# A change to a kernel

A Trainium2 kernel in raw Bass. Each change is traced through the code before it is run; then its result is given, and at the end why.

## The inputs

From the reference program:

~~~python
D_MODEL = 1024
BATCH = 1
SEQ = 256
DEPTH = 2
N_A_LAYERS = DEPTH // 2
N_B_LAYERS = DEPTH - N_A_LAYERS
HG_HEADS = 8
HG_DK = D_MODEL // HG_HEADS
HG_DV = D_MODEL // HG_HEADS
HG_CHUNK = 32
SW_Q_HEADS = 16
SW_KV_HEADS = 4
SW_HEAD_DIM = D_MODEL // SW_Q_HEADS
SW_GROUP = SW_Q_HEADS // SW_KV_HEADS
SW_WINDOW = 128
ROPE_THETA = 500000.0
ROPE_DIMS = SW_HEAD_DIM // 4
PEER_HEADS = 8
PEER_NKEYS = 128
PEER_EXPERTS = PEER_NKEYS * PEER_NKEYS
PEER_QDIM = 256
PEER_HALF = PEER_QDIM // 2
PEER_TOPK = 16
PEER_TOKEN_BLOCK = 128
DN_ALPHA = (2.0 * DEPTH) ** 0.25
DN_BETA = (8.0 * DEPTH) ** -0.25
LN_EPS = 1e-5
RMS_EPS = 1e-6
kernel_name = "yoco_hgrn2_swa_sink_peer_deepnorm"
F32 = jnp.float32
_drawn_inputs = setup_inputs
def setup_inputs(seed: int = 0) -> dict:
    key = jax.random.key(seed)
    ks = jax.random.split(key, 20)
    D = D_MODEL
    HGW = HG_HEADS * HG_DK
    nrm = jax.random.normal
    x = nrm(ks[0], (BATCH, SEQ, D), F32)
    positions = (jnp.arange(SEQ, dtype=jnp.int32)[None, :]
                 + jax.random.randint(ks[1], (BATCH, 1), 0, SEQ, dtype=jnp.int32))
    col_scale = jnp.concatenate([jnp.ones((2 * HGW,), F32), DN_BETA * jnp.ones((HGW,), F32),
                                 jnp.ones((HGW,), F32)]) * (D ** -0.5)
    hg_w_in = nrm(ks[2], (N_A_LAYERS, D, 4 * HGW), F32) * col_scale
    hg_lb = 0.1 * nrm(ks[3], (N_A_LAYERS + 1, HGW), F32)
    hg_norm_w = 1.0 + 0.02 * nrm(ks[4], (N_A_LAYERS, HG_HEADS * HG_DV), F32)
    hg_w_o = nrm(ks[5], (N_A_LAYERS, HG_HEADS * HG_DV, D), F32) * ((HG_HEADS * HG_DV) ** -0.5) * DN_BETA
    sw_w_q = nrm(ks[6], (N_B_LAYERS, D, SW_Q_HEADS * SW_HEAD_DIM), F32) * (D ** -0.5)
    sw_sinks = 0.5 * nrm(ks[7], (N_B_LAYERS, SW_Q_HEADS), F32)
    sw_w_o = nrm(ks[8], (N_B_LAYERS, SW_Q_HEADS * SW_HEAD_DIM, D), F32) * ((SW_Q_HEADS * SW_HEAD_DIM) ** -0.5) * DN_BETA
    kvw = SW_KV_HEADS * SW_HEAD_DIM
    w_kv = jnp.concatenate([nrm(ks[9], (D, kvw), F32) * (D ** -0.5),
                            nrm(ks[10], (D, kvw), F32) * (D ** -0.5) * DN_BETA], axis=1)
    peer_w_q = nrm(ks[11], (DEPTH, D, PEER_HEADS * PEER_QDIM), F32) * (D ** -0.5)
    peer_sub_keys = nrm(ks[12], (DEPTH, PEER_HEADS, 2, PEER_NKEYS, PEER_HALF), F32) * (PEER_HALF ** -0.5)
    peer_u = nrm(ks[13], (DEPTH, PEER_EXPERTS, D), F32) * (D ** -0.5)
    peer_v = nrm(ks[14], (DEPTH, PEER_EXPERTS, D), F32) * DN_BETA
    ln_mix_g = 1.0 + 0.02 * nrm(ks[15], (DEPTH, D), F32)
    ln_mix_b = 0.02 * nrm(ks[16], (DEPTH, D), F32)
    ln_ffn_g = 1.0 + 0.02 * nrm(ks[17], (DEPTH, D), F32)
    ln_ffn_b = 0.02 * nrm(ks[18], (DEPTH, D), F32)
    return {"x": x, "positions": positions, "hg_w_in": hg_w_in, "hg_lb": hg_lb,
            "hg_norm_w": hg_norm_w, "hg_w_o": hg_w_o, "sw_w_q": sw_w_q, "sw_sinks": sw_sinks,
            "sw_w_o": sw_w_o, "w_kv": w_kv, "peer_w_q": peer_w_q, "peer_sub_keys": peer_sub_keys,
            "peer_u": peer_u, "peer_v": peer_v, "ln_mix_g": ln_mix_g, "ln_mix_b": ln_mix_b,
            "ln_ffn_g": ln_ffn_g, "ln_ffn_b": ln_ffn_b}
def setup_inputs(seed=0):
    import zlib
    import numpy as np
    out = dict(_drawn_inputs(seed))
    spreads = {}
    factors = {'hg_lb': 2.963, 'sw_sinks': 29.238}
    for name, (base, spread) in spreads.items():
        noise = np.random.default_rng([zlib.crc32(name.encode()), seed]).standard_normal(out[name].shape)
        drawn = base * np.exp(spread * noise) if base else spread * noise
        out[name] = __import__('jax').numpy.asarray(drawn.astype(out[name].dtype))
    for name, factor in factors.items():
        out[name] = (out[name] * factor).astype(out[name].dtype)
    return out
~~~

## The kernel

This version passes the check below. Parts that the changes do not touch are left out, as marked.

~~~python
from contextlib import ExitStack
import numpy as np
import concourse.bass as bass
from concourse import mybir
F32 = mybir.dt.float32
F32R = mybir.dt.float32r
BF16 = mybir.dt.bfloat16
I32 = mybir.dt.int32
U32 = mybir.dt.uint32
ALU = mybir.AluOpType
ACT = mybir.ActivationFunctionType
AX = mybir.AxisListType.X
P = 128
D = 1024
SEQ = 256
TB = SEQ // P
DC = D // P
HEADS = 8
CHUNK = 32
NCH = SEQ // CHUNK
CPB = P // CHUNK
QH = 16
KVH = 4
GRP = QH // KVH
HD = D // QH
ROPE = HD // 4
HALF = ROPE // 2
THETA = 500000.0
TOPK = 16
NKEYS = 128
NHC = 2 * HEADS
DEPTH = 2
ALPHA = (2.0 * DEPTH) ** 0.25
LN_EPS = 1e-5
RMS_EPS = 1e-6
LOWEST = -3.0e38
TWO_PI = 6.283185307179586
# ... lines 38 to 40 left out
PI_IN = 3.1415925
ROUND = 12582912.0
UNIT = 1024
RAW = 4
RING = 4
AHEAD = 2
U_F = 0
U_Q = U_F + DC
U_I = U_Q + DC
U_G = U_I + DC
U_O0 = U_G + DC
U_PQ0 = U_O0 + DC
U_EARLY0 = U_PQ0 + NHC
U_KV = U_EARLY0 + 2 * NKEYS
U_WQ = U_KV + DC // 2
U_O1 = U_WQ + DC
U_PQ1 = U_O1 + DC
U_EARLY1 = U_PQ1 + NHC
N_UNITS = U_EARLY1 + 2 * NKEYS
EARLY = 24
EARLY_EXP = 4
TILES_LOOP = 4
TRIPS = (NKEYS - EARLY - 4) // TILES_LOOP
U_PQ = (U_PQ0, U_PQ1)
U_EARLY = (U_EARLY0, U_EARLY1)
U_DOWN = tuple(u + EARLY for u in U_EARLY)
U_REST = tuple(u + 2 * EARLY for u in U_EARLY)
U_END = tuple(u + 2 * NKEYS for u in U_EARLY)
OH = 8
QT = 512 // NKEYS
GATE_TRIPS = SEQ // (4 * QT)
STOP_UNITS = {1: U_PQ0 + 4, 2: U_KV + 4, 3: U_PQ1 + 4}
def head_at(j):
    return 2 * (j % 2) + j // 2
class Chain:
    def __init__(self, eng, sem):
        self.eng, self.sem, self.n, self.more = eng, sem, 0, 0
    def __call__(self, ins):
        self.n += 1
        ins.then_inc(self.sem, 1)
        self.eng.wait_ge(self.sem, self.n + self.more)
    def enter(self, i, per_trip):
        self.start, self.per_trip, self.more = self.n, per_trip, i * per_trip
    def leave(self, trips):
        assert self.n - self.start == self.per_trip, (self.n - self.start, self.per_trip)
        self.n, self.more = self.start + self.per_trip * trips, 0
def build(nc, xT, positions, stream, keys, lb, norm_w, sinks, ln, out, stages=99):
    with ExitStack() as ctx:
        def sb(name, shape, dt=F32):
            return ctx.enter_context(nc.sbuf_tensor(name, shape, dt))
        def sem(name):
            return ctx.enter_context(nc.semaphore(name))
# ... lines 93 to 110 left out
        def overlaid(*groups):
            sizes = []
            keep = {}
            for g in groups:
                inner = ExitStack()
                for name, shape, dt in g:
                    keep[name] = inner.enter_context(nc.sbuf_tensor(name, shape, dt))
                sizes.append(sum(int(np.prod(s[1:])) * (2 if dt == BF16 else 4) for _, s, dt in g))
                inner.close()
            ctx.enter_context(nc.sbuf_tensor(f"room_{groups[0][0][0]}", [P, max(sizes) // 4], F32))
            return keep
# ... lines 122 to 126 left out
        hi, lo, onehot2, weighted = his["hi"], los["lo"], his["onehot2"], los["weighted"]
# ... lines 128 to 134 left out
        big = overlaid(
            [("gates", [P, NKEYS, SEQ], F32)],
            [("fT", [P, HEADS, SEQ], F32), ("kT", [P, HEADS, SEQ], F32), ("decT", [P, HEADS, SEQ], F32),
             ("qT", [P, HEADS, SEQ], F32), ("klT", [P, HEADS, SEQ], F32), ("kl_row", [P, TB, D], F32),
             ("v_row", [P, TB, D], F32), ("g_row", [P, TB, D], F32), ("o_row", [P, TB, D], F32),
             ("state", [P, NCH, D], F32), ("att", [P, TB, D], F32), ("norm_t", [P, D], F32),
             ("first", [P, SEQ], F32), ("tmp", [P, SEQ], F32), ("mask_att", [P, P], I32),
             ("mask_first", [P, CHUNK], F32), ("lb_t", [P, 2, HEADS], F32), ("lb_m", [P, HEADS], F32),
             ("lb_f", [P, HEADS], F32), ("lb_1", [P, HEADS], F32), ("ssq", [P, TB, HEADS], F32),
# ... lines 144 to 166 left out
        B = type("Big", (), big)
        h_row, ln_par = B.h_row, B.ln_par
        acc = ctx.enter_context(nc.psum_tensor("acc", [P, TB, D], F32))
        wk = ctx.enter_context(nc.psum_tensor("wk", [P, 4, 512], F32))
        raw_in = [sem(f"raw_in{i}") for i in range(RAW)]
        hi_ready, lo_ready, unit_done = sem("hi_ready"), sem("lo_ready"), sem("unit_done")
# ... lines 173 to 190 left out
        q_ready, sc_ready, sc_copied, sc_done = (
            sem("q_ready"), sem("sc_ready"), sem("sc_copied"), sem("sc_done"))
        gate_in, gate_exp, choice_ready, choice_turned, choice_read = (
            sem("gate_in"), sem("gate_exp"), sem("choice_ready"), sem("choice_turned"), sem("choice_read"))
        onehot1_ready, onehot2_ready = sem("onehot1_ready"), sem("onehot2_ready")
        weighted_pool, weighted_act = sem("weighted_pool"), sem("weighted_act")
        gate_mm, gate_read, early_weighed = sem("gate_mm"), sem("gate_read"), sem("early_weighed")
        w_hi_ready = sem("w_hi_ready")
        act_ready, w_ready, tile_done = sem("act_ready"), sem("w_ready"), sem("tile_done")
        aq_read, akv_read, roped, a_turned, a_turn_read = (
            sem("aq_read"), sem("akv_read"), sem("roped"), sem("a_turned"), sem("a_turn_read"))
# ... lines 202 to 206 left out
        def split_hi(act, c, i=0):
            if type(i) is int and c + RING * i >= N_UNITS:
                return
            act.wait_ge(raw_in[c % RAW], 16 * (c // RAW + 1) + 16 * i)
            if type(i) is not int or c >= RING:
                act.wait_ge(unit_done, c - RING + 1 + RING * i)
            act.activation(hi[:, c % RING, :], raw[:, c % RAW, :], ACT.Copy).then_inc(hi_ready, 1)
        def split_lo(eng, c, i=0):
            if type(i) is int and c + RING * i >= N_UNITS:
                return
            eng.wait_ge(hi_ready, c + 1 + RING * i)
            eng.tensor_tensor(lo[:, c % RING, :], raw[:, c % RAW, :], hi[:, c % RING, :].bitcast(F32),
                              ALU.subtract).then_inc(lo_ready, 1)
        @block.sync
        def _(sp):
            n_units = N_UNITS if stages > 90 else STOP_UNITS.get(stages, N_UNITS)
            for c in range(RING):
                sp.dma_start(raw[:, c % RAW, :], stream[c]).then_inc(raw_in[c % RAW], 16)
                if c == 0:
                    xt_raw = B.o_row[:].rearrange("p a b -> p (a b)").rearrange("p (c t) -> p c t", c=DC)
                    for k in range(4):
                        sp.dma_start(xt_raw[:, 2 * k:2 * k + 2, :], xT[:, 2 * k:2 * k + 2, :]).then_inc(
                            xT_in[k], 16)
            with sp.Fori(1, n_units // RING) as i:
                for c in range(RING):
                    sp.wait_ge(lo_ready, c - RAW + 1 + RING * i)
# ... lines 233 to 238 left out
        def _(pool):
# ... lines 240 to 260 left out
                own(pool.memset(B.freq[:, k:k + 1], float(np.float32(THETA) ** np.float32(-2 * k / ROPE))))
            pool.memset(B.att[:], 0.0).then_inc(consts, 1)
            pool.wait_ge(lo_ready, U_Q + AHEAD)
            with pool.Fori(0, (U_O0 - U_Q) // RING) as i:
                for c in range(RING):
                    split_lo(pool, U_Q + AHEAD + c, i)
            def weigh_onehots(l):
                def step(c, i):
                    n = 4 * GATE_TRIPS * l + c
                    pool.wait_ge(onehot1_ready, 2 * GATE_TRIPS * l + c // 2 + 1 + 2 * i)
                    if n >= 4 or type(i) is not int:
                        pool.wait_ge(gate_mm, n - 3 + 4 * i)
                    gate = gateT[:, bass.ds(4 * QT * i + QT * c, QT)]
                    pool.tensor_tensor(
                        weighted[:, c],
                        onehot1[:, c // 2, :, c % 2 * QT:(c % 2 + 1) * QT].rearrange("p k t -> p t k"),
                        gate.unsqueeze(2).broadcast_to([P, QT, NKEYS]), ALU.mult).then_inc(
                        weighted_pool, 1)
                pool.wait_ge(choice_read, TB * (l + 1))
                for c in range(3):
                    step(c, 0)
                with pool.Fori(1, GATE_TRIPS) as i:
                    for c in range(3):
                        step(c, i)
            for k in range(min(2 * DEPTH, stages)):
                if k % 2 == 0:
                    pool.wait_ge(unit_done, (U_O0, U_O1)[k // 2] + 1)
                    pool.dma_start(B.keys_t[:], keys[k // 2]).then_inc(keys_in, 16)
                else:
                    pool.wait_ge(unit_done, U_END[k // 2] - 8)
                for a in range(2):
                    pool.dma_start(ln_par[:, a, :], ln[k, a:a + 1, :].rearrange("a d -> (a d)")
                                   .partition_broadcast(P)).then_inc(par_in, 16)
                if k % 2 == 0 and stages > k + 1:
                    pool.wait_ge(lo_ready, U_PQ[k // 2] + AHEAD)
                    with pool.Fori(0, (NHC + EARLY) // RING) as i:
                        for c in range(RING):
                            split_lo(pool, U_PQ[k // 2] + AHEAD + c, i)
                    weigh_onehots(k // 2)
                if k == 1 and stages > 2:
# ... lines 301 to 308 left out
        def _(pe):
            def col_unit(c, i, bank, parts=None):
                pe.wait_ge(lo_ready, c + 1 + RING * i)
                s = c % RING
                for dc in range(DC):
                    if parts is not None and dc % 2 == 0:
                        pe.wait_ge(parts, dc // 2 + 1)
                    wh, wl = hi[:, s, dc * P:(dc + 1) * P], lo[:, s, dc * P:(dc + 1) * P]
                    o = wk[:, bank, 0:SEQ]
                    pe.matmul(o, wh, hT_hi[:, dc, :], start=(dc == 0), stop=False)
                    pe.matmul(o, wh, hT_lo[:, dc, :], start=False, stop=False)
                    last = pe.matmul(o, wl, hT_hi[:, dc, :], start=False, stop=(dc == DC - 1))
                last.then_inc(unit_done, 1)
            def residual(tb):
                t = slice(tb * P, (tb + 1) * P)
                for dc in range(DC):
                    o = acc[:, tb, dc // 2 * 2 * P:(dc // 2 + 1) * 2 * P]
                    eye = ident_pad[:, 1 - dc % 2:3 - dc % 2, :].rearrange("p a b -> p (a b)")
                    pe.matmul(o, hT_hi[:, dc, t], eye, start=(dc % 4 == 0), stop=False,
                              skip_group_check=True)
                    pe.matmul(o, hT_lo[:, dc, t], eye, start=False, stop=False, skip_group_check=True)
            def row_unit(u, k, dsts, start=True, block0=None):
                pe.wait_ge(lo_ready, u + k + 1)
                s = (u + k) % RING
                for tb in range(TB):
                    for j in range(2):
# ... lines 335 to 340 left out
                        last = pe.matmul(dsts[tb], hl, wh, start=False, stop=(dc == DC - 1),
                                         skip_group_check=True)
                    if tb == 0 and block0 is not None:
                        last.then_inc(block0, 1)
                last.then_inc(unit_done, 1)
            def row_units(u, dsts, start=True, block0=None):
                for k in range(4):
                    row_unit(u, k, dsts, start, block0 if k == 3 else None)
            def turn(n, src, rows=None):
                for g in range(4):
                    tb, half = divmod(g, 2)
                    if half == 0 and rows is not None:
                        pe.wait_ge(row_ready, rows + tb + 1)
                    for b in range(4):
                        dc = 4 * half + b
                        last = pe.transpose(wk[:, g, b * P:(b + 1) * P], src[:, tb, dc * P:(dc + 1) * P],
                                            ident[:])
                    last.then_inc(turned, 1)
                pe.wait_ge(turn_lo, 4 * n + 4)
            def hgrn():
                for c in range(4):
                    col_unit(U_F + c, 0, c, xT_ready if c == 0 else None)
                with pe.Fori(1, 4) as i:
                    for c in range(4):
                        pe.wait_ge(proj_read, c - 3 + 4 * i)
                        col_unit(U_F + c, i, c)
                pe.wait_ge(proj_read, 2 * DC)
                for g in range(2):
# ... lines 369 to 385 left out
                def chunk_delta(c):
                    tb, r = c // CPB, slice(c % CPB * CHUNK, (c % CPB + 1) * CHUNK)
                    if c >= 2:
                        pe.wait_ge(state_ready, c - 1)
                    for h in range(HEADS):
                        f = slice(h * P, (h + 1) * P)
                        last = pe.matmul(wk[:, 2 * (c % 2) + h // 4, h % 4 * P:(h % 4 + 1) * P],
                                         B.kl_row[r, tb, f], B.v_row[r, tb, f], start=True, stop=True)
                    last.then_inc(delta, 1)
# ... lines 395 to 427 left out
            def scores(l, c, i):
                n = NHC * l + c
                pe.wait_ge(q_ready, n + 1 + 4 * i)
                if n >= 2 or type(i) is not int:
                    pe.wait_ge(sc_copied, n - 1 + 4 * i)
                key = B.keys_t[:, bass.ds(c + 4 * i, 1), :].rearrange("p o k -> p (o k)")
                for tb in range(TB):
                    t = slice(tb * P, (tb + 1) * P)
                    last = pe.matmul(wk[:, 2 + c % 2, t], B.q_t[:, c % 2, t], key, start=True, stop=True)
                last.then_inc(sc_ready, 1)
            def choice_step(l, c, i):
                n = NHC * l + c
                if n >= 2 or type(i) is not int:
                    pe.wait_ge(q_ready, n - 1 + 4 * i)
                col_unit(U_PQ[l] + c, i, c % 2)
                if c >= 1:
                    scores(l, c - 1, i)
            def peer(l):
                for c in range(4):
                    if c == 1:
                        pe.wait_ge(keys_in, 16 * (l + 1))
                    choice_step(l, c, 0)
                with pe.Fori(1, 4) as i:
                    for c in range(4):
                        if c == 0:
                            pe.wait_ge(q_ready, NHC * l - 1 + 4 * i)
                            col_unit(U_PQ[l], i, 0)
                            scores(l, 3, i - 1)
                        else:
                            choice_step(l, c, i)
                scores(l, 3, 3)
                for tb in range(TB):
                    residual(tb)
                pe.wait_ge(q_ready, NHC * (l + 1))
                pe.wait_ge(sc_copied, NHC * (l + 1))
                for c in range(4):
                    col_unit(U_EARLY[l] + c, 0, c)
                with pe.Fori(1, EARLY // 4) as i:
                    for c in range(4):
                        pe.wait_ge(act_ready, NKEYS * l + c - 3 + 4 * i)
                        col_unit(U_EARLY[l] + c, i, c)
                pe.wait_ge(act_ready, NKEYS * l + EARLY)
                for tb in range(TB):
                    pe.wait_ge(choice_ready, TB * l + tb + 1)
                    for a, src in enumerate((B.gate[:, tb].rearrange("p h k -> p (h k)"),
                                             B.key_sel[:, tb, 0, :], B.key_sel[:, tb, 1, :])):
                        last = pe.transpose(wk[:, tb, a * P:(a + 1) * P], src, ident[:])
                    last.then_inc(choice_turned, 1)
                def gate_step(c, i):
                    n = 4 * GATE_TRIPS * l + c
                    pe.wait_ge(onehot2_ready, 2 * GATE_TRIPS * l + c // 2 + 1 + 2 * i)
                    if c < 3:
                        pe.wait_ge(weighted_pool, 3 * GATE_TRIPS * l + c + 1 + 3 * i)
                    else:
                        pe.wait_ge(weighted_act, GATE_TRIPS * l + 1 + i)
                    if n >= 4 or type(i) is not int:
                        pe.wait_ge(gate_read, n - 3 + 4 * i)
                        pe.wait_ge(early_weighed, 2 * GATE_TRIPS * l + c // 2 - 1 + 2 * i)
                    for b in range(QT):
                        last = pe.matmul(wk[:, c, b * P:(b + 1) * P], onehot2[:, c // 2, c % 2 * QT + b, :],
                                         weighted[:, c, b, :], start=True, stop=True)
                    last.then_inc(gate_mm, 1)
                pe.wait_ge(choice_read, TB * (l + 1))
                for c in range(4):
                    gate_step(c, 0)
                with pe.Fori(1, GATE_TRIPS) as i:
                    for c in range(4):
                        gate_step(c, i)
                def down(c, i, n, slot, final=False):
                    pe.wait_ge(lo_ready, c + 1 + RING * i)
                    pe.wait_ge(w_ready, NKEYS * l + n + 1)
                    s = c % RING
                    for tb in range(TB):
                        wh, wl = w_hi[:, slot, tb * P:(tb + 1) * P], w_lo[:, slot, tb * P:(tb + 1) * P]
                        for half in range(2):
                            f = slice(half * 512, (half + 1) * 512)
                            pe.matmul(acc[:, tb, f], wh, hi[:, s, f], start=False, stop=False,
                                      skip_group_check=True)
                            pe.matmul(acc[:, tb, f], wh, lo[:, s, f], start=False, stop=False,
                                      skip_group_check=True)
                            last = pe.matmul(acc[:, tb, f], wl, hi[:, s, f], start=False, stop=final,
                                             skip_group_check=True)
                        if tb == 0 and final:
                            last.then_inc(sum_block0, 1)
                    last.then_inc(unit_done, 1)
                with pe.Fori(0, EARLY // 4) as i:
                    for c in range(4):
                        down(U_DOWN[l] + c, i, c + 4 * i, c % 2)
                u = U_REST[l]
                pe.wait_ge(gate_read, 4 * GATE_TRIPS * (l + 1))
                pe.wait_ge(early_weighed, 2 * GATE_TRIPS * (l + 1))
                col_unit(u, 0, EARLY % 4)
                col_unit(u + 1, 0, (EARLY + 1) % 4)
                down(u + 2, 0, EARLY, 0)
                with pe.Fori(0, TRIPS) as i:
                    for b in range(TILES_LOOP):
                        n = EARLY + 1 + b
                        c = u + 3 + 2 * b
                        pe.wait_ge(act_ready, NKEYS * l + n - 2 + 4 * i)
                        col_unit(c, 2 * i, (n + 1) % 4)
                        down(c + 1, 2 * i, n + 4 * i, n % 2)
                c = U_END[l] - 5
                for n in (NKEYS - 3, NKEYS - 2):
                    pe.wait_ge(act_ready, NKEYS * l + n - 2)
                    col_unit(c, 0, (n + 1) % 4)
                    down(c + 1, 0, n, n % 2)
                    c += 2
# ... lines 535 to 538 left out
                def turn_group(g, blocks):
                    bank = (g + 2) % 4
                    for b in range(4):
                        last = pe.transpose(wk[:, bank, b * P:(b + 1) * P], blocks[b], ident[:])
                    last.then_inc(a_turned, 1)
# ... lines 544 to 573 left out
                def value_step(n):
                    tb, kv = divmod(n, KVH)
                    pe.wait_ge(probs, n + 1)
                    parts = (0, 1) if tb else (1,)
                    if n >= 1:
                        pe.wait_ge(p_read, n)
                    for j in range(GRP):
                        for part in parts:
                            o = wk[:, j // 2, (j % 2 * 2 + part) * P:(j % 2 * 2 + part + 1) * P]
                            last = pe.transpose(o, B.prob[:, n % 2, j, part * P:(part + 1) * P], ident[:])
                    last.then_inc(p_turned, 1)
# ... lines 585 to 623 left out
        def _(act):
            own = Chain(act, act_own)
            def turn_step(n):
                for g in range(4):
                    tb, half = divmod(g, 2)
                    act.wait_ge(turned, 4 * n + g + 1)
                    act.activation(hT_hi[:, 4 * half:4 * half + 4, tb * P:(tb + 1) * P],
                                   wk[:, g, :].rearrange("p (b t) -> p b t", b=4),
                                   ACT.Copy).then_inc(turn_hi, 1)
            def norm_step(k):
                act.wait_ge(var_ready, k + 1)
                act.activation(rstd[:], rinv[:], ACT.Sqrt).then_inc(rstd_ready, 1)
            def hgrn():
# ... lines 637 to 643 left out
                for c in range(DC):
                    split_hi(act, U_F + c + AHEAD)
                    act.wait_ge(unit_done, U_F + c + 1)
                    act.activation(B.fT[:, c, :], wk[:, c % 4, 0:SEQ], ACT.Sigmoid).then_inc(proj_read, 1)
                act.wait_ge(lb_shift, 1)
                act.activation(B.lb_t[:], B.lb_t[:], ACT.Exp).then_inc(lb_exp, 1)
                with act.Fori(0, 2) as i:
                    for c in range(4):
                        split_hi(act, U_Q + c + AHEAD, i)
                        act.wait_ge(unit_done, U_Q + c + 1 + RING * i)
                        act.activation(B.qT[:, bass.ds(4 * i + c, 1), :].rearrange("p o t -> p (o t)"),
                                       wk[:, c, 0:SEQ], ACT.Silu).then_inc(proj_read, 1)
                for g in range(2):
                    for k in range(4):
                        split_hi(act, U_I + 4 * g + k + AHEAD)
                    act.wait_ge(unit_done, U_I + 4 * g + 4)
                    act.activation(B.v_row[:, :, g * 512:(g + 1) * 512], wk[:, 2 * g:2 * g + 2, :],
                                   ACT.Copy).then_inc(row_read, 1)
# ... lines 662 to 668 left out
                act.wait_ge(consts, 1)
                for a, scale in enumerate((0.0, 1.0, 0.0)):
                    last = act.activation(ident_pad[:, a, :], ident[:], ACT.Copy, scale=scale)
                last.then_inc(ident_ready, 1)
# ... lines 673 to 675 left out
                act.activation(cos_t[:], B.ang[:], ACT.Sin).then_inc(tables, 1)
                act.wait_ge(unit_done, U_G + 4)
                act.activation(B.g_row[:, :, 0:512], acc[:, :, 0:512], ACT.Silu).then_inc(row_read, 1)
                for k in range(2):
# ... lines 680 to 685 left out
                for tb in range(TB):
                    act.wait_ge(o_sq, tb + 1)
                    act.activation(B.ssq[:, tb, :], B.ssq[:, tb, :], ACT.Sqrt).then_inc(o_rms, 1)
                act.wait_ge(unit_done, U_G + 8)
                act.activation(B.g_row[:, :, 512:1024], wk[:, 0:2, :], ACT.Silu).then_inc(row_read, 1)
                turn_step(0)
# ... lines 692 to 695 left out
            def peer(l):
                def q_step(c, i):
                    n = NHC * l + c
                    act.wait_ge(unit_done, U_PQ[l] + c + 1 + RING * i)
                    if n >= 2 or type(i) is not int:
                        act.wait_ge(sc_ready, n - 1 + 4 * i)
                    act.activation(B.q_t[:, c % 2, :], wk[:, c % 2, 0:SEQ], ACT.Copy).then_inc(
                        q_ready, 1)
                def s_step(c, i):
                    n = NHC * l + c
                    act.wait_ge(sc_ready, n + 1 + 4 * i)
                    if n >= 2 or type(i) is not int:
                        act.wait_ge(sc_done, n - 1 + 4 * i)
                    act.activation(B.sc[:, c % 2].rearrange("p b k -> p (b k)"),
                                   wk[:, 2 + c % 2, 0:SEQ], ACT.Copy).then_inc(sc_copied, 1)
                for c in range(4):
                    split_hi(act, U_PQ[l] + c + AHEAD)
                    q_step(c, 0)
                    if c:
                        s_step(c - 1, 0)
                with act.Fori(1, 4) as i:
                    for c in range(4):
                        split_hi(act, U_PQ[l] + c + AHEAD, i)
                        if c == 0:
                            act.wait_ge(unit_done, U_PQ[l] + 1 + RING * i)
                            act.wait_ge(sc_ready, NHC * l - 1 + 4 * i)
                            act.activation(B.q_t[:, 0, :], wk[:, 0, 0:SEQ], ACT.Copy).then_inc(
                                q_ready, 1)
                            s_step(3, i - 1)
                        else:
                            q_step(c, i)
                            s_step(c - 1, i)
                s_step(3, 3)
                for tb, (first, last) in enumerate(((0, EARLY_EXP), (EARLY_EXP, EARLY // 4))):
                    with act.Fori(first, last) as i:
                        for c in range(4):
                            split_hi(act, U_EARLY[l] + c + AHEAD, i)
                            act.wait_ge(unit_done, U_EARLY[l] + c + 1 + RING * i)
                            act.activation(B.gates[:, bass.ds(4 * i + c, 1), :].rearrange(
                                "p o t -> p (o t)"), wk[:, c, 0:SEQ], ACT.Gelu).then_inc(act_ready, 1)
                    act.wait_ge(gate_in, TB * l + tb + 1)
                    act.activation(B.gate[:, tb], B.gate[:, tb], ACT.Exp).then_inc(gate_exp, 1)
                for tb in range(TB):
                    act.wait_ge(choice_turned, TB * l + tb + 1)
                    t = slice(tb * P, (tb + 1) * P)
                    act.activation(gateT[:, t], wk[:, tb, 0:P], ACT.Copy)
                    act.activation(key1T[:, t], wk[:, tb, P:2 * P], ACT.Copy)
                    act.activation(key2T[:, t], wk[:, tb, 2 * P:3 * P], ACT.Copy).then_inc(choice_read, 1)
                def gate_trip(i):
                    n = 4 * GATE_TRIPS * l
                    act.wait_ge(onehot1_ready, 2 * GATE_TRIPS * l + 2 + 2 * i)
                    if l > 0 or type(i) is not int:
                        act.wait_ge(gate_mm, n + 4 * i)
                    for b in range(QT):
                        last = act.activation(weighted[:, 3, b, :], onehot1[:, 1, :, QT + b], ACT.Copy,
                                              scale=gateT[:, bass.ds(4 * QT * i + 3 * QT + b, 1)])
                    last.then_inc(weighted_act, 1)
                    for c in range(4):
                        act.wait_ge(gate_mm, n + c + 1 + 4 * i)
                        act.activation(
                            B.gates[:, EARLY:, bass.ds(4 * QT * i + QT * c, QT)],
                            wk[:, c, :].rearrange("p (t k) -> p k t", t=QT)[:, EARLY:, :],
                            ACT.Copy).then_inc(gate_read, 1)
                gate_trip(0)
                with act.Fori(1, GATE_TRIPS) as i:
                    gate_trip(i)
                def gelu(n, i, c, ci):
                    act.wait_ge(unit_done, c + 1 + RING * ci)
                    act.wait_ge(w_ready, NKEYS * l + n - 1 + 4 * i)
                    act.activation(gelu_a[:, n % 2, :], wk[:, n % 4, 0:SEQ], ACT.Gelu).then_inc(
                        act_ready, 1)
                act.wait_ge(early_weighed, 2 * GATE_TRIPS * (l + 1))
                with act.Fori(0, EARLY // 4) as i:
                    for c in range(4):
                        act.wait_ge(unit_done, U_DOWN[l] + c - 1 + RING * i)
                        act.activation(w_hi[:, c % 2, :], B.gates[:, bass.ds(4 * i + c, 1), :].rearrange(
                            "p o t -> p (o t)"), ACT.Copy).then_inc(w_hi_ready, 1)
                        split_hi(act, U_DOWN[l] + c + AHEAD, i)
                u = U_REST[l]
                split_hi(act, u + 2)
                gelu(EARLY, 0, u, 0)
                split_hi(act, u + 3)
                split_hi(act, u + 4)
                with act.Fori(0, TRIPS) as i:
                    for b in range(TILES_LOOP):
                        n, c = EARLY + 1 + b, u + 3 + 2 * b
# ... lines 782 to 792 left out
            def attention():
                for u in range(U_KV, U_KV + 4):
                    split_hi(act, u + AHEAD)
                act.wait_ge(unit_done, U_KV + 4)
                act.activation(B.kv_row[:, :, 0, :], wk[:, 0:2, 0:KVH * HD], ACT.Copy)
                act.activation(B.kv_row[:, :, 1, :], wk[:, 0:2, KVH * HD:], ACT.Copy,
                               scale=1.0 / ALPHA).then_inc(akv_read, 1)
                for half in range(2):
                    for k in range(4):
                        split_hi(act, U_WQ + 4 * half + k + AHEAD)
                    act.wait_ge(unit_done, U_WQ + 4 * half + 4)
                    act.activation(B.q_row[:, :, half * 512:(half + 1) * 512],
                                   acc[:, half, :].rearrange("p (b f) -> p b f", b=TB),
# ... lines 806 to 819 left out
                for n in range(TB * KVH + 2):
# ... lines 821 to 831 left out
                    if n < TB * KVH:
                        first = 0 if n >= KVH else P
                        act.wait_ge(shifted, n + 1)
                        for j in range(GRP):
# ... lines 836 to 853 left out
        def _(dve):
            own = Chain(dve, dve_own)
            def turn_step(n):
                for g in range(4):
                    tb, half = divmod(g, 2)
                    t = slice(tb * P, (tb + 1) * P)
                    dve.wait_ge(turn_hi, 4 * n + g + 1)
                    dve.tensor_tensor(hT_lo[:, 4 * half:4 * half + 4, t],
                                      wk[:, g, :].rearrange("p (b t) -> p b t", b=4),
                                      hT_hi[:, 4 * half:4 * half + 4, t].bitcast(F32),
                                      ALU.subtract).then_inc(turn_lo, 1)
            def layer_norm(k, u_last, u_half=None):
                def half_stats(tb, half):
                    return dve.bn_stats(stats[:, tb, half, :], acc[:, tb, half * 512:(half + 1) * 512])
                if u_half is not None:
                    dve.wait_ge(unit_done, u_half + 1)
                    for tb in range(TB):
                        half_stats(tb, 0)
                for tb in range(TB):
                    if tb == 0:
                        dve.wait_ge(sum_block0, k + 1)
                    else:
                        dve.wait_ge(unit_done, u_last + 1)
                    if u_half is None:
                        half_stats(tb, 0)
# ... lines 879 to 945 left out
                    def chunks(ap):
                        return ap.rearrange("p (n s) -> p n s", s=CHUNK)
# ... lines 948 to 979 left out
                def weigh_gate(half):
                    f = slice(half * 512, (half + 1) * 512)
                    dve.wait_ge(row_read, 3 + half)
                    return dve.scalar_tensor_tensor(
                        B.g_row[:, :, f], B.g_row[:, :, f], 1.0 / ALPHA,
                        B.norm_t[:, f].unsqueeze(1).broadcast_to([P, TB, 512]), ALU.mult, ALU.mult)
# ... lines 986 to 1010 left out
            def peer(l):
# ... lines 1012 to 1055 left out
                    dve.tensor_tensor(B.gate[:, tb], B.top_s[:, tb],
                                      B.top_s[:, tb, :, 0:1].broadcast_to([P, HEADS, TOPK]),
                                      ALU.subtract).then_inc(gate_in, 1)
                    j = B.top_j[:, tb].rearrange("p h k -> p (h k)")
                    dve.tensor_scalar(B.j_int[:, 0, :], j, 4, None, ALU.logical_shift_right)
                    own(dve.tensor_scalar(B.j_int[:, 1, :], j, 15, None, ALU.bitwise_and))
                    own(dve.tensor_copy(B.j_f[:], B.j_int[:]))
                    i4 = B.idx[:, tb].rearrange("p (h c) k -> p h c k", c=2)
                    for c in range(2):
                        own(dve.tensor_tensor(
                            B.pick[:], iota[:, 0:TOPK].unsqueeze(1).broadcast_to([P, HEADS * TOPK, TOPK]),
                            B.j_f[:, c, :].unsqueeze(2).broadcast_to([P, HEADS * TOPK, TOPK]),
                            ALU.is_equal))
                        own(dve.tensor_tensor(
                            B.picked[:].rearrange("p (h k) a -> p h k a", h=HEADS),
                            B.pick[:].rearrange("p (h k) a -> p h k a", h=HEADS),
                            i4[:, :, c, :].unsqueeze(2).broadcast_to([P, HEADS, TOPK, TOPK]), ALU.mult))
                        own(dve.tensor_reduce(B.key_sel[:, tb, c, :], B.picked[:], AX, ALU.add))
                for tb in range(TB):
                    dve.wait_ge(gate_exp, TB * l + tb + 1)
                    own(dve.tensor_reduce(B.gsum[:, tb, :], B.gate[:, tb], AX, ALU.add))
                    own(dve.reciprocal(B.gsum[:, tb, :], B.gsum[:, tb, :]))
                    dve.scalar_tensor_tensor(B.gate[:, tb], B.gate[:, tb], 1.0 / ALPHA,
                                             B.gsum[:, tb, :].unsqueeze(2).broadcast_to([P, HEADS, TOPK]),
                                             ALU.mult, ALU.mult).then_inc(choice_ready, 1)
                dve.wait_ge(choice_read, TB * (l + 1))
                def weigh_early(c, i):
                    dve.wait_ge(gate_read, 4 * GATE_TRIPS * l + 2 * c + 2 + 4 * i)
                    t = bass.ds(4 * QT * i + 2 * QT * c, 2 * QT)
                    acts = B.gates[:, 0:EARLY, t]
                    dve.tensor_tensor(
                        acts, acts, wk[:, 2 * c:2 * c + 2, :].rearrange("p b (t k) -> p k (b t)", t=QT)[
                            :, 0:EARLY, :], ALU.mult).then_inc(early_weighed, 1)
                def onehot_step(c, i):
                    n = 4 * GATE_TRIPS * l + 2 * c
                    later = l > 0 or type(i) is not int
                    if later:
                        dve.wait_ge(weighted_pool, 3 * GATE_TRIPS * l - 1 + c + 3 * i)
                        if c == 1:
                            dve.wait_ge(weighted_act, GATE_TRIPS * l + i)
                    t = bass.ds(4 * QT * i + OH * c, OH)
                    dve.tensor_tensor(onehot1[:, c], iota_b[:],
                                      key1T[:, t].unsqueeze(1).broadcast_to([P, NKEYS, OH]),
                                      ALU.is_equal).then_inc(onehot1_ready, 1)
                    if later:
                        dve.wait_ge(gate_mm, n - 2 + 4 * i)
                    dve.tensor_tensor(onehot2[:, c], iota[:].unsqueeze(1).broadcast_to([P, OH, NKEYS]),
                                      key2T[:, t].unsqueeze(2).broadcast_to([P, OH, NKEYS]),
                                      ALU.is_equal).then_inc(onehot2_ready, 1)
                    if type(i) is not int:
                        weigh_early(c, i - 1)
                for c in range(2):
                    onehot_step(c, 0)
                with dve.Fori(1, GATE_TRIPS) as i:
                    for c in range(2):
                        onehot_step(c, i)
                for c in range(2):
                    weigh_early(c, GATE_TRIPS - 1)
                def weigh(n, i):
                    dve.wait_ge(act_ready, NKEYS * l + n + 1 + 4 * i)
                    dve.wait_ge(w_ready, NKEYS * l + n + 4 * i)
                    at = bass.ds(n + 4 * i, 1)
                    g = B.gates[:, at, :].rearrange("p o t -> p (o t)")
                    dve.tensor_tensor(w_full[:], gelu_a[:, n % 2, :], g, ALU.mult)
                    own(dve.tensor_tensor(w_hi[:, n % 2, :], gelu_a[:, n % 2, :], g, ALU.mult))
                    dve.tensor_tensor(w_lo[:, n % 2, :], w_full[:], w_hi[:, n % 2, :].bitcast(F32),
                                      ALU.subtract).then_inc(w_ready, 1)
                dve.wait_ge(lo_ready, U_DOWN[l] + AHEAD)
                with dve.Fori(0, EARLY // 4) as i:
                    for c in range(4):
                        dve.wait_ge(w_hi_ready, EARLY * l + c + 1 + 4 * i)
                        dve.tensor_tensor(w_lo[:, c % 2, :], B.gates[:, bass.ds(4 * i + c, 1), :].rearrange(
                            "p o t -> p (o t)"), w_hi[:, c % 2, :].bitcast(F32), ALU.subtract).then_inc(
                            w_ready, 1)
                        split_lo(dve, U_DOWN[l] + c + AHEAD, i)
                u = U_REST[l]
                split_lo(dve, u + 2)
                dve.wait_ge(unit_done, U_DOWN[l] + EARLY - 1)
                weigh(EARLY, 0)
                split_lo(dve, u + 3)
                split_lo(dve, u + 4)
                with dve.Fori(0, TRIPS) as i:
                    own.enter(i, TILES_LOOP)
                    for b in range(TILES_LOOP):
                        n, c = EARLY + 1 + b, u + 3 + 2 * b
                        dve.wait_ge(unit_done, c - 2 + 8 * i)
                        weigh(n, i)
                        split_lo(dve, c + 2, 2 * i)
# ... lines 1144 to 1146 left out
                for n in range(NKEYS - 3, NKEYS):
                    dve.wait_ge(unit_done, c - 2)
                    weigh(n, 0)
                    split_lo(dve, c + 2)
# ... lines 1151 to 1154 left out
            def attention():
                for u in range(U_KV, U_KV + 4):
                    split_lo(dve, u + AHEAD)
                def rope(v, tb):
                    n = v.shape[1]
                    c = cos_t[:, tb].unsqueeze(1).broadcast_to([P, n, HALF])
                    s = sin_t[:, tb].unsqueeze(1).broadcast_to([P, n, HALF])
                    a, b = v[:, :, 0:HALF], v[:, :, HALF:ROPE]
                    dve.tensor_tensor(B.rt[:, 0, 0:n, :], a, c, ALU.mult)
                    dve.tensor_tensor(B.rt[:, 1, 0:n, :], b, s, ALU.mult)
                    dve.tensor_tensor(B.rt[:, 2, 0:n, :], b, c, ALU.mult)
                    own(dve.tensor_tensor(B.rt[:, 3, 0:n, :], a, s, ALU.mult))
                    dve.tensor_tensor(a, B.rt[:, 0, 0:n, :], B.rt[:, 1, 0:n, :], ALU.subtract)
                    return dve.tensor_tensor(b, B.rt[:, 2, 0:n, :], B.rt[:, 3, 0:n, :], ALU.add)
# ... lines 1169 to 1185 left out
                def normalize(n):
                    tb, kv = divmod(n, KVH)
                    dve.wait_ge(a_out, n + 1)
                    dve.tensor_tensor(
                        B.ao_row[:, tb, kv * GRP * HD:(kv + 1) * GRP * HD].rearrange(
                            "p (a b d) -> p a b d", a=2, b=2),
                        wk[:, 2 + n % 2, 0:GRP * HD].rearrange(
                            "p (a b d) -> p a b d", a=2, b=2),
                        B.rnorm[:, n % 2, :].rearrange("p (b a) -> p a b", b=2).unsqueeze(3).broadcast_to(
                            [P, 2, 2, HD]), ALU.mult).then_inc(a_norm, 1)
                dve.wait_ge(consts, 2)
                for n in range(TB * KVH + 2):
                    if n < TB * KVH:
                        tb, kv = divmod(n, KVH)
                        s, first = n % 2, (0 if tb else P)
                        dve.wait_ge(logits, n + 1)
                        if n >= 2:
# ... lines 1203 to 1236 left out
def col_blocks(w):
    return w.reshape(DC, P, -1, P).transpose(2, 1, 0, 3).reshape(-1, P, UNIT)
def row_blocks(w):
    return w.reshape(DC // 2, 2, P, -1, 512).transpose(3, 0, 2, 1, 4).reshape(-1, P, UNIT)
def peer_units(w_q, u_tab, v_tab):
    up = u_tab.reshape(NKEYS, P, DC, P).transpose(0, 3, 2, 1).reshape(NKEYS, P, UNIT)
    down = v_tab.reshape(NKEYS, P, D)
    rest = np.empty((2 * (NKEYS - EARLY), P, UNIT), up.dtype)
    rest[0] = up[EARLY]
    rest[1:-1:2] = up[EARLY + 1:]
    rest[2::2] = down[EARLY:-1]
    rest[-1] = down[-1]
    return [col_blocks(w_q), up[:EARLY], down[:EARLY], rest]
def kernel(x, positions, hg_w_in, hg_lb, hg_norm_w, hg_w_o, sw_w_q, sw_sinks, sw_w_o, w_kv, peer_w_q,
# ... lines 1251 to 1274 left out
    args = [nc.dram_tensor(k, a.shape, mybir.dt.from_np(a.dtype), kind="ExternalInput").ap()
            for k, a in arrays.items()]
    out = nc.dram_tensor("out_dram", (P, TB, D), F32, kind="ExternalOutput").ap()
# ... lines 1278 to 1281 left out
~~~

## The check

Each version is built for the chip and then run in the instruction-level simulator with its race detector on. The run must end, and the outputs must be finite and agree with the reference within bounds. A version can fail by a data race, a semaphore race, a deadlock, NaN or inf, wrong values, a read of memory that it has not written, or a refusal by the build. The simulator fills memory that was never written with NaN and refuses most reads of bytes that still belong to an earlier tile.

## Change 1, to the kernel above

~~~diff
--- before.py
+++ after.py
@@ -58,7 +58,8 @@
 U_EARLY1 = U_PQ1 + NHC
 N_UNITS = U_EARLY1 + 2 * NKEYS
 EARLY = 24
-EARLY_EXP = 4
+EARLY_EXP = 3
+EARLY_TURN = 5
 TILES_LOOP = 4
 TRIPS = (NKEYS - EARLY - 4) // TILES_LOOP
 U_PQ = (U_PQ0, U_PQ1)
@@ -276,10 +277,14 @@
                         onehot1[:, c // 2, :, c % 2 * QT:(c % 2 + 1) * QT].rearrange("p k t -> p t k"),
                         gate.unsqueeze(2).broadcast_to([P, QT, NKEYS]), ALU.mult).then_inc(
                         weighted_pool, 1)
-                pool.wait_ge(choice_read, TB * (l + 1))
+                pool.wait_ge(choice_read, TB * l + 1)
                 for c in range(3):
                     step(c, 0)
-                with pool.Fori(1, GATE_TRIPS) as i:
+                with pool.Fori(1, GATE_TRIPS // TB) as i:
+                    for c in range(3):
+                        step(c, i)
+                pool.wait_ge(choice_read, TB * l + 2)
+                with pool.Fori(GATE_TRIPS // TB, GATE_TRIPS) as i:
                     for c in range(3):
                         step(c, i)
             for k in range(min(2 * DEPTH, stages)):
@@ -462,17 +467,26 @@
                 pe.wait_ge(sc_copied, NHC * (l + 1))
                 for c in range(4):
                     col_unit(U_EARLY[l] + c, 0, c)
-                with pe.Fori(1, EARLY // 4) as i:
+                with pe.Fori(1, EARLY_TURN) as i:
                     for c in range(4):
                         pe.wait_ge(act_ready, NKEYS * l + c - 3 + 4 * i)
                         col_unit(U_EARLY[l] + c, i, c)
-                pe.wait_ge(act_ready, NKEYS * l + EARLY)
-                for tb in range(TB):
+                def turn_choice(tb):
                     pe.wait_ge(choice_ready, TB * l + tb + 1)
                     for a, src in enumerate((B.gate[:, tb].rearrange("p h k -> p (h k)"),
                                              B.key_sel[:, tb, 0, :], B.key_sel[:, tb, 1, :])):
                         last = pe.transpose(wk[:, tb, a * P:(a + 1) * P], src, ident[:])
                     last.then_inc(choice_turned, 1)
+                pe.wait_ge(act_ready, NKEYS * l + 4 * EARLY_TURN - 3)
+                turn_choice(0)
+                with pe.Fori(EARLY_TURN, EARLY // 4) as i:
+                    for c in range(4):
+                        if c == 0:
+                            pe.wait_ge(choice_read, TB * l + 1)
+                        pe.wait_ge(act_ready, NKEYS * l + c - 3 + 4 * i)
+                        col_unit(U_EARLY[l] + c, i, c)
+                pe.wait_ge(act_ready, NKEYS * l + EARLY)
+                turn_choice(1)
                 def gate_step(c, i):
                     n = 4 * GATE_TRIPS * l + c
                     pe.wait_ge(onehot2_ready, 2 * GATE_TRIPS * l + c // 2 + 1 + 2 * i)
@@ -487,8 +501,9 @@
                         last = pe.matmul(wk[:, c, b * P:(b + 1) * P], onehot2[:, c // 2, c % 2 * QT + b, :],
                                          weighted[:, c, b, :], start=True, stop=True)
                     last.then_inc(gate_mm, 1)
-                pe.wait_ge(choice_read, TB * (l + 1))
                 for c in range(4):
+                    if c == 1:
+                        pe.wait_ge(choice_read, TB * (l + 1))
                     gate_step(c, 0)
                 with pe.Fori(1, GATE_TRIPS) as i:
                     for c in range(4):
@@ -726,21 +741,29 @@
                             q_step(c, i)
                             s_step(c - 1, i)
                 s_step(3, 3)
-                for tb, (first, last) in enumerate(((0, EARLY_EXP), (EARLY_EXP, EARLY // 4))):
+                def early_acts(first, last):
                     with act.Fori(first, last) as i:
                         for c in range(4):
                             split_hi(act, U_EARLY[l] + c + AHEAD, i)
                             act.wait_ge(unit_done, U_EARLY[l] + c + 1 + RING * i)
                             act.activation(B.gates[:, bass.ds(4 * i + c, 1), :].rearrange(
                                 "p o t -> p (o t)"), wk[:, c, 0:SEQ], ACT.Gelu).then_inc(act_ready, 1)
+                def gate_exps(tb):
                     act.wait_ge(gate_in, TB * l + tb + 1)
                     act.activation(B.gate[:, tb], B.gate[:, tb], ACT.Exp).then_inc(gate_exp, 1)
-                for tb in range(TB):
+                def copy_choice(tb):
                     act.wait_ge(choice_turned, TB * l + tb + 1)
                     t = slice(tb * P, (tb + 1) * P)
                     act.activation(gateT[:, t], wk[:, tb, 0:P], ACT.Copy)
                     act.activation(key1T[:, t], wk[:, tb, P:2 * P], ACT.Copy)
                     act.activation(key2T[:, t], wk[:, tb, 2 * P:3 * P], ACT.Copy).then_inc(choice_read, 1)
+                early_acts(0, EARLY_EXP)
+                gate_exps(0)
+                early_acts(EARLY_EXP, EARLY_TURN)
+                copy_choice(0)
+                gate_exps(1)
+                early_acts(EARLY_TURN, EARLY // 4)
+                copy_choice(1)
                 def gate_trip(i):
                     n = 4 * GATE_TRIPS * l
                     act.wait_ge(onehot1_ready, 2 * GATE_TRIPS * l + 2 + 2 * i)
@@ -1071,14 +1094,12 @@
                             B.pick[:].rearrange("p (h k) a -> p h k a", h=HEADS),
                             i4[:, :, c, :].unsqueeze(2).broadcast_to([P, HEADS, TOPK, TOPK]), ALU.mult))
                         own(dve.tensor_reduce(B.key_sel[:, tb, c, :], B.picked[:], AX, ALU.add))
-                for tb in range(TB):
                     dve.wait_ge(gate_exp, TB * l + tb + 1)
                     own(dve.tensor_reduce(B.gsum[:, tb, :], B.gate[:, tb], AX, ALU.add))
                     own(dve.reciprocal(B.gsum[:, tb, :], B.gsum[:, tb, :]))
                     dve.scalar_tensor_tensor(B.gate[:, tb], B.gate[:, tb], 1.0 / ALPHA,
                                              B.gsum[:, tb, :].unsqueeze(2).broadcast_to([P, HEADS, TOPK]),
                                              ALU.mult, ALU.mult).then_inc(choice_ready, 1)
-                dve.wait_ge(choice_read, TB * (l + 1))
                 def weigh_early(c, i):
                     dve.wait_ge(gate_read, 4 * GATE_TRIPS * l + 2 * c + 2 + 4 * i)
                     t = bass.ds(4 * QT * i + 2 * QT * c, 2 * QT)
@@ -1104,9 +1125,14 @@
                                       ALU.is_equal).then_inc(onehot2_ready, 1)
                     if type(i) is not int:
                         weigh_early(c, i - 1)
+                dve.wait_ge(choice_read, TB * l + 1)
                 for c in range(2):
                     onehot_step(c, 0)
-                with dve.Fori(1, GATE_TRIPS) as i:
+                with dve.Fori(1, GATE_TRIPS // TB) as i:
+                    for c in range(2):
+                        onehot_step(c, i)
+                dve.wait_ge(choice_read, TB * l + 2)
+                with dve.Fori(GATE_TRIPS // TB, GATE_TRIPS) as i:
                     for c in range(2):
                         onehot_step(c, i)
                 for c in range(2):
~~~

### Trace

1. The diff in order.
- Constants: `EARLY_EXP` 4→3, new `EARLY_TURN = 5`.
- Pool `weigh_onehots`: waits `choice_read` at `TB*l+1`, runs trips 0 to 7, waits `TB*l+2`, runs trips 8 to 15; touches `weighted`, `onehot1`, `gateT`.
- PE early units: loop 1..4, `turn_choice(0)` into `wk` bank 0, loop 5, `turn_choice(1)` into bank 1.
- PE gate steps: the `choice_read` wait moves from before c=0 to c=1.
- ACT: early activations, exponentials and copies interleaved.
- DVE: the gate normalisation joins the earlier `tb` loop, and the full `choice_read` wait goes.
- DVE one-hots: split 0..7 and 8..15 with waits `TB*l+1` and `TB*l+2`; touches `onehot1`, `onehot2`, `key1T`, `key2T`.

2. Constants by hand. `QT = 4`, `GATE_TRIPS = 256/16 = 16`, `GATE_TRIPS // TB = 8`, `EARLY // 4 = 6`. Trip i of the gate phase covers tokens 16i to 16i+15, so trips 0 to 7 cover 0 to 127 (block 0), and trip 8 starts at 128. The split agrees with `t = slice(tb * P, (tb + 1) * P)` in `copy_choice`, for Pool's `gateT` and for DVE's `key1T` and `key2T`.

3. Does ACT read `gateT` of block 1 too early? `gate_trip(0)` stands after `copy_choice(1)` on the same queue. At i=8 it waits `onehot1_ready` at 32l+18, which DVE reaches only after its wait `TB*l+2`. At i=0 the columns are 12 to 15, from block 0. Ordered.

4. PSUM banks. `turn_choice(0)` writes bank 0 after `act_ready` at 128l+17, which means that unit 16, the last user of bank 0, has been read. Units 17 to 19 sit in banks 1 to 3. At trip 5, c=0 waits `choice_read` at 2l+1 before unit 20 overwrites bank 0, so ACT's three copies are done. `turn_choice(1)` follows `act_ready` 128l+24. Gate step c=0 writes bank 0 while ACT may read bank 1: different banks. c=1 waits 2l+2 before bank 1. No collision.

5. Can the new waits form a cycle? ACT gives `gate_exp` 1 after units 0 to 11, none of which needs DVE's choice. DVE then gives `choice_ready` 1 and goes to block 1's `gate_in`. PE, past unit 19, transposes; ACT copies; `choice_read` becomes 1; PE starts unit 20, whose splits came in trip 4 (c=2: 16+2+2=20). ACT then takes `gate_exps(1)`, whose `gate_in` 2 does not need unit 20. Trip 5 splits units 22 to 25, with `unit_done` needed up to 22 units. No cycle appears in the printed lines.

6. DVE's merged loop. `B.gate[:, tb]` and `B.gsum[:, tb, :]` are per block, and each `own(...)` waits for its producer, so the reduction, reciprocal and product remain ordered. `B.key_sel[:, 0]` is complete before `choice_ready` 1. PE reads block 0 while DVE writes block 1 of the same tensors: disjoint bytes.

7. `B.gates[:, EARLY:, ...]` overlies the choice buffers. ACT's first such copy comes after `copy_choice(1)`, hence after `choice_turned` 2 and after both `choice_ready` increments. PE and DVE have finished with those buffers.

8. Where do `onehot2` and `weighted` lie? The printed line is `hi, lo, onehot2, weighted = his["hi"], los["lo"], his["onehot2"], los["weighted"]`. It comes right after `overlaid`, which returns a dict `keep` by name and gives its groups the same room. The calls (lines 122 to 126) are left out, but the pairing says that `onehot2` shares the room of the `hi` ring and `weighted` the room of the `lo` ring. Per partition the ring is 4 slots of 1024 four-byte elements, 16 KiB; `onehot2` is 2·8·128 = 2048 elements and `weighted` 4·4·128 = 2048, each 8 KiB at four bytes, exactly two slots.

9. Which two slots? Every unit base is a multiple of 4: `U_EARLY0 = 56`, `U_EARLY1 = 348`. At the gate phase of the passing code, units `U_DOWN` and `U_DOWN+1` (early 24 and 25) have already been split, into slots 0 and 1, and must survive until `down`. The overlay can therefore only use slots 2 and 3. The passing code fits this: ACT waits `early_weighed` at `2 * GATE_TRIPS * (l + 1)` before it splits `U_DOWN+2` into slot 2. Early units 22 and 23 are the last users of slots 2 and 3 before the gate phase.

10. Before the change, what ordered the one-hots after units 22 and 23? DVE's `dve.wait_ge(choice_read, TB * (l + 1))` needed both copies, the copies needed PE's transposes, and PE began those after `act_ready` at `EARLY`, when all 24 units were done.

11. After the change, DVE's `onehot_step(0, 0)` waits only `choice_read` at 2l+1. In program order DVE also has `gate_exp` 2 behind it, but ACT issues `gate_exps(1)` before `early_acts(EARLY_TURN, EARLY // 4)`. For l=0 and i=0, `later` is false, so no `gate_mm` wait stands before `onehot2[:, 0]`. For l=1, `gate_mm` at 62 or 64 was met in the previous layer.

12. Same interval on the other engines. ACT's trip 5 runs `split_hi` for 22 and 23 into `hi` slots 2 and 3; Pool's `split_lo` reads those slots; PE's `col_unit` reads them as weights. None of these waits on `onehot2_ready`, and DVE waits on none of them. A write of `onehot2` is unordered with a write and reads of the same bytes.

13. Pool and `weighted`. Pool's splitting loop ends with early unit 25, whose `split_hi` needs `unit_done` for 22 units, that is through unit 21. PE's reads of `lo` slots 2 and 3 for units 22 and 23 may still be going on when `step(0, 0)` writes `weighted`; the wait `TB*l+1` was met earlier and `onehot1_ready` comes from DVE. This is a second unordered pair.

14. Weighing. Token ranges, PSUM banks and progress hold. The fault forecast is that the one-hot phase now starts while early units 22 and 23 still use the ring halves over which the names place `onehot2` and `weighted`. The exact layout is left out, and that is the remaining doubt. The race detector should meet DVE's write against ACT, Pool or PE in layer 0, before any output is compared; wrong values rank behind it. The forecast is a data race.

Verdict before the run: it fails with a data race (chance of passing: 17 in 100).

### Result

The version failed with a data race.

~~~text
RaceCondition: Single-core race (core 0)
WRITE(onehot2) without proper synchronization with prior op READ(hi) which is Pool instruction #91, but this WRITE is only synchronized with Pool instructions through #88.
Prior Instruction I-192 :  PL TensorTensor wait:S[hi_ready]>=R[Pool_tmp_189] out=[dt.float32r@lo_set+2048:[[4096, 128], [1, 1024]]] in=[dt.float32@raw_set+2048:[[4096, 128], [1, 1024]], dt.float32@hi_set+2048:[[4096, 128], [1, 1024]]] op=AluOpType.subtract  update:S[lo_ready]++1
Current Instruction I-6713 : DVE TensorTensor out=[dt.float32@onehot2_set:[[2048, 128], [1, 1024]]] in=[dt.float32@iota_set:[[128, 128], [0, 8], [1, 128]], dt.float32@key2T_set:[[256, 128], [1, 8], [0, 128]]] op=AluOpType.is_equal  update:S[onehot2_ready]++1
~~~

## Trying a fix

Steps 11 and 12 found it: Pool #91 reads `hi` slot 2 (`hi_set+2048`), while DVE's `onehot2` write is synchronized only through Pool #88. DVE must wait for early unit 23; through `onehot1_ready`, that also orders step 13's `weighted` writes, which a wait before `onehot2` alone would not.

~~~diff
--- before.py
+++ after.py
@@ -1127,4 +1127,5 @@
                         weigh_early(c, i - 1)
                 dve.wait_ge(choice_read, TB * l + 1)
+                dve.wait_ge(unit_done, U_EARLY[l] + EARLY)
                 for c in range(2):
                     onehot_step(c, 0)
~~~

PE's increment for unit 23 follows its reads of both rings, and through `lo_ready` and `hi_ready` Pool's split and ACT's write. DVE's one-hots and Pool's products then follow all of them. No cycle shows: DVE has already given `gate_in` and `choice_ready` for both blocks, and units 20 to 23 need nothing later from it. Block 1's copy may still overlap block 0's one-hots. A second race over left-out layout remains the main risk. Chance of passing: 88 in 100.

The patched version passed the check.

The run confirms that the added order removes the reported race and exposes no second failure in the check; the patched version was not run on a chip. The patch cures the fault. It gives up the overlap of block 0's first `onehot1` write with early units 20 to 23. A place to mend instead is before `onehot2[:, c]`, with a second wait in Pool before `step(0, 0)`.

## Why change 1 failed

The rule: bytes shared under two names may be written under one name only after the earlier accesses under the other name are done. Before the change, DVE's `choice_read` wait at `TB * (l + 1)` led back to PE's `act_ready` at `NKEYS * l + EARLY`, so all 24 early units were finished.

A chip could be harmed too: the Trainium skill's architecture page says engines run in parallel and synchronise only through semaphores.

The trace in hindsight. Steps 11 and 12 decided it, on the overlay derived in steps 8 and 9. The layout rested on left-out lines; the message settles slot 2 of `hi`, and 2048 elements of `onehot2` fit slots 2 and 3. For `weighted` over `lo`, step 13's second race remains likely rather than shown. The patched version orders Pool's `step(0, 0)` after all early units through `onehot1_ready`, so it lacks that race as well.

To carry over. When a wait is weakened, list every buffer the old wait also protected, including ones sharing bytes under another name, and check that the last users of those bytes still come first.
